# A change to a kernel

A Trainium2 kernel in Tile. Each change is traced through the code before it is run; then its result is given, and at the end why.

## The inputs

From the reference program:

~~~python
D_MODEL = 2048
BATCH = 1
SEQ = 256
DEPTH = 2
RMS_EPS = 1e-6
CONV_WIDTH = 4
LRU_WIDTH = D_MODEL
LRU_BLOCKS = 16
LRU_BLOCK = LRU_WIDTH // LRU_BLOCKS
LRU_C = 8.0
MLSTM_WIDTH = D_MODEL
MLSTM_HEADS = 8
MLSTM_HEAD_DIM = MLSTM_WIDTH // MLSTM_HEADS
MLSTM_QKV_BLOCK = 4
MLSTM_QKV_BLOCKS = MLSTM_WIDTH // MLSTM_QKV_BLOCK
MLSTM_CHUNK = 128
MLSTM_GN_EPS = 1e-6
EVEN_MIX = LRU_WIDTH + MLSTM_WIDTH
RWKV_WIDTH = 2 * D_MODEL
RWKV_HEAD_DIM = 64
RWKV_HEADS = RWKV_WIDTH // RWKV_HEAD_DIM
RWKV_DECAY_RANK = 96
RWKV_A_RANK = 96
RWKV_GN_EPS = 64e-5
kernel_name = 'hybrid_rglru_mlstm_rwkv7'
_first_inputs = setup_inputs
_narrow_inputs = setup_inputs
~~~

The reference program's inputs, by name, type and shape:

~~~text
x: float32 [1, 256, 2048]
l0_norm_pre: float32 [2048]
l0_w_in: float32 [2048, 8192]
l0_lru_conv_w: float32 [4, 2048]
l0_lru_conv_b: float32 [2048]
l0_lru_wa: float32 [16, 128, 128]
l0_lru_ba: float32 [2048]
l0_lru_wx: float32 [16, 128, 128]
l0_lru_bx: float32 [2048]
l0_lru_lambda: float32 [2048]
l0_m_conv_w: float32 [4, 2048]
l0_m_conv_b: float32 [2048]
l0_m_wq: float32 [512, 4, 4]
l0_m_wk: float32 [512, 4, 4]
l0_m_wv: float32 [512, 4, 4]
l0_m_wi: float32 [6144, 8]
l0_m_bi: float32 [8]
l0_m_wf: float32 [6144, 8]
l0_m_bf: float32 [8]
l0_m_skip: float32 [2048]
l0_m_gn: float32 [2048]
l0_w_out: float32 [4096, 2048]
l0_norm_post: float32 [2048]
l1_norm_pre: float32 [2048]
l1_w_in: float32 [2048, 16384]
l1_mu_rkv: float32 [12288]
l1_mu_w: float32 [2048]
l1_mu_a: float32 [2048]
l1_w0: float32 [4096]
l1_w1: float32 [2048, 96]
l1_w2: float32 [96, 4096]
l1_a0: float32 [4096]
l1_a1: float32 [2048, 96]
l1_a2: float32 [96, 4096]
l1_k_k: float32 [4096]
l1_k_a: float32 [4096]
l1_r_k: float32 [64, 64]
l1_gn_g: float32 [4096]
l1_gn_b: float32 [4096]
l1_w_out: float32 [4096, 2048]
l1_norm_post: float32 [2048]
~~~

## The kernel

This version passes the check below. Parts that the changes do not touch are left out, as marked.

~~~python
from contextlib import ExitStack
import concourse.bass as bass
import concourse.tile as tile
from concourse import mybir
from concourse._compat import with_exitstack
F32 = mybir.dt.float32
F32R = mybir.dt.float32r
AF = mybir.ActivationFunctionType
ALU = mybir.AluOpType
ADD, SUB, MUL, MAX, MIN = ALU.add, ALU.subtract, ALU.mult, ALU.max, ALU.min
P = 128
T = 256
D = 2048
KD = D // P
MIX = 2 * D
KM = MIX // P
EPS = 1e-6
GN0_EPS = 1e-6
GN1_EPS = 64e-5
# ... lines 20 to 28 left out
    at, out = 0, {}
# ... lines 30 to 32 left out
    return out, at
O0, NV0 = _offsets(V0)
O1, NV1 = _offsets(V1)
# ... lines 36 to 48 stand in the diff
    def add(self, gen, lane=0):
        if not self.lanes[lane]:
            self.ready[lane] = max(self.ready[lane], self.now)
        self.lanes[lane].append(gen)
        return gen
    def advance(self, i):
        try:
# ... lines 56 to 61 stand in the diff
        for i, q in enumerate(self.lanes):
            while q and self.ready[i] <= self.now:
                self.advance(i)
    def pending(self, gen):
        return any(gen in q for q in self.lanes)
# ... lines 67 to 72 stand in the diff
    def __init__(self, tc, eng):
        self.tc, self.eng, self.last = tc, eng, None
    def _chain(self, r):
        ins = getattr(r, "ins", r)
        if self.last is not None:
            self.tc.add_manual_dep(ins, self.last.name, mybir.DependencyInfo(
                mybir.DependencyClass.NoSync, mybir.DependencyReason.DATA), reason="order")
        self.last = ins
        return r
    def matmul(self, *a, **k):
        return self._chain(self.eng.matmul(*a, **k))
    def transpose(self, **k):
        return self._chain(self.eng.transpose(**k))
@with_exitstack
def two_layers(ctx, tc, x, gpost, cst, selc, v0, v1, w_in0, w_out0, w_in1, w_out1, lruw, qkvw,
               wif, gbias, lora1, lora2, out, dbg=None):
# ... lines 89 to 95 stand in the diff
    hp = ctx.enter_context(tc.tile_pool(name="hp", bufs=8))
    yp = ctx.enter_context(tc.tile_pool(name="yp", bufs=8))
    wp = ctx.enter_context(tc.tile_pool(name="wp", bufs=2))
    sp = ctx.enter_context(tc.tile_pool(name="small", bufs=2))
    pg = ctx.enter_context(tc.tile_pool(name="pg", bufs=4, space=PS))
    pm = ctx.enter_context(tc.tile_pool(name="pm", bufs=4, space=PS))
    dr = ctx.enter_context(tc.tile_pool(name="dr", bufs=1, space=bass.MemoryType.DRAM))
    def gbank():
        return pg.tile([P, 512], F32, name="gb", tag="gb")
# ... lines 105 to 113 stand in the diff
    x1d = dr.tile([4, P, 2, 512], F32, name="x1d")
    def activ(o, i, f, scale=1.0, bias=0.0, acc=None):
        if acc is None:
            act.activation(out=o, in_=i, func=f, scale=scale, bias=bias)
        else:
            act.activation(out=o, in_=i, func=f, scale=scale, bias=bias, accum_out=acc)
    vref = {}
    def vs0(name, i):
        return vref[0][:, O0[name][0] + i:O0[name][0] + i + 1]
    def va0(name):
        return vref[0][:, O0[name][0]:O0[name][0] + O0[name][1]]
    def split_w(raw, w=512):
        hi = wp.tile([P, 2, 512], F32R, name="whi", tag="whi", bufs=HI_BUFS)
        lo = wp.tile([P, 2, 512], F32R, name="wlo", tag="wlo", bufs=LO_BUFS)
        with tc.high_priority(offset=AHEAD):
            act.copy(hi[:, :, 0:w], raw[:, :, 0:w])
            dve.tensor_tensor(lo[:, :, 0:w], raw[:, :, 0:w], hi[:, :, 0:w].bitcast(F32), SUB)
        return hi, lo
    def load_w(src):
        raw = wp.tile([P, 2, 512], F32, name="raw", tag="raw", bufs=RAW_BUFS)
        nc.sync.dma_start(raw, src.rearrange("p (k f) -> p k f", k=2))
        return raw
    def in_mms(banks, hi, lo, pc, npieces, h, nft, rate):
        def mm(part, kk, f, hx, first=False, last=False):
            pe.matmul(banks[f // 2][:, (f % 2) * T:(f % 2 + 1) * T], lhsT=part[:, kk, f * P:(f + 1) * P], rhs=hx,
                      start=first, stop=last, skip_group_check=True)
        hs = [tuple(t[:, (2 * pc + kk) % 4, :] for t in h[(2 * pc + kk) // 4]) for kk in range(2)]
        for kk in range(2):
# ... lines 142 to 151 left out
    def in_proj(wsrc, h, rate):
        banks = [gbank(), gbank()]
        for pc in range(8):
            raw = load_w(wsrc[pc])
            hi, lo = split_w(raw)
            in_mms(banks, hi, lo, pc, 8, h, 4, rate)
        return banks
    def half(banks, f):
        return banks[f // 2][:, (f % 2) * T:(f % 2 + 1) * T]
    def split_y(src, yl):
        yh = hp.tile([P, 4, T], F32R, name="yh", tag="hp")
# ... lines 163 to 182 stand in the diff
            for pc in range(14):
                piece(c, pc, pair[c])
        wv_.drain()
        finish()
        for c in range(2):
            for pc in range(14, 16):
                piece(c, pc, pair[c])
# ... lines 190 to 218 stand in the diff
                    activ(hh[:, i, :], bf, AF.Copy, scale=g(4 * c + i))
                    dve.scalar_tensor_tensor(hl[:, i, :], bf, g(4 * c + i), hh[:, i, :].bitcast(F32), MUL, SUB)
            h.append((hh, hl))
        return h
    def conv(o, u, w, b):
        activ(o, u, AF.Identity, scale=w[3], bias=b)
# ... lines 225 to 238 left out
    def silu2(banks, sz):
        for b in range(2):
            bk = banks[b].rearrange("p (a t) -> p a t", a=2)
            s = sz[:, 2 * b:2 * b + 2, :]
# ... lines 243 to 286 stand in the diff
        gbs = c0.tile([8, 2], F32, name="gbs")
        nc.sync.dma_start(vec1, v1)
        d0 = c0.tile([P, 8, 16], F32, name="d0")
# ... lines 290 to 385 left out
        gt = c0.tile([8, 8, T], F32, name="gt")
        gf, gi, e, r1, r2, r3, aj, Mt = (gt[:, i, :] for i in range(8))
        aT = c0.tile([P, 4, 8], F32, name="aT")
        def gates():
            gs = s0.tile([40, T], F32, name="gs", tag="gs", bufs=1)
            act.copy(gs, gacc[64:104, :])
            dve.tensor_tensor(gs, gs, gacc[0:40, :], ADD)
            act.copy(gf, gs[32:40, :])
            dve.tensor_scalar(gf, gf, gbs[:, 1:2], None, ADD)
# ... lines 395 to 401 stand in the diff
            onesr = s0.tile([8, T], F32, name="onesr", tag="onesr", bufs=1)
            pool.memset(onesr, 1.0)
            dve.tensor_tensor_scan(r1, onesr, gf, 0.0, MUL, ADD)
# ... lines 405 to 411 stand in the diff
                    pe.transpose(out=b[:, (2 * i + tt) * 8:(2 * i + tt + 1) * 8], in_=src[:, tt * P:(tt + 1) * P], identity=ident[0:8, 0:8])
            dve.tensor_copy(aT[:, 0:2, :], b[:, 0:16].rearrange("p (a h) -> p a h", a=2))
            activ(aT[:, 2:4, :], b[:, 16:32].rearrange("p (a h) -> p a h", a=2), AF.Exp, scale=-1.0)
# ... lines 415 to 429 stand in the diff
            pe.matmul(nb[1][:, 0:257], lhsT=Dt[:, T:384], rhs=vtok[:, 1, hd, :], start=False, stop=True)
            st = s0.tile([P, 2, 6], F32, name="st", tag="st")
            mv = s0.tile([P, 2, 2], F32, name="mv", tag="mv")
# ... lines 433 to 454 left out
            for f in range(2):
                i = 2 * hd + f
                xm2 = xm2s[i // 4][:, i % 4, :]
                sk = s0.tile([P, T], F32, name="sk", tag="sk")
                activ(sk, xm2, AF.Copy, scale=hskip[:, i:i + 1])
                dve.scalar_tensor_tensor(xm2, b[:, f * T:(f + 1) * T], vs0("gn", i), sk, MUL, ADD)
# ... lines 461 to 467 stand in the diff
                b = mbank()
                pe.matmul(b[:, 0:T], lhsT=lwv[:, f, 0, :], rhs=yc[:, f, :], start=True, stop=True, skip_group_check=True)
                pe.matmul(b[:, T:2 * T], lhsT=lwv[:, f, 1, :], rhs=yc[:, f, :], start=False, stop=True, skip_group_check=True)
# ... lines 471 to 489 left out
        for c in range(4):
            banks = in_proj(w_in0[(8 + c) * 8:(9 + c) * 8], h, L0A / 10)
            wv_.drain(prev)
# ... lines 493 to 498 left out
        for c in range(4):
# ... lines 500 to 502 left out
            if c == 0:
                wv_.drain(prev)
# ... lines 505 to 511 left out
            banks = in_proj(w_in0[(4 + c) * 8:(5 + c) * 8], h, L0B / 10)
            wv_.drain(g1_)
# ... lines 514 to 518 left out
        for c in range(4):
            banks = in_proj(w_in0[(12 + c) * 8:(13 + c) * 8], h, L0B / 10)
            wv_.drain(heads[c])
            sz = t4("sz")
            silu2(banks, sz)
            ys = xm2s[c]
# ... lines 525 to 527 left out
            for i in range(8):
                nc.sync.dma_start(dbg["y0"][:, 4 * i:4 * i + 4, :], y0[i])
        def get_y(g):
# ... lines 531 to 550 stand in the diff
                nc.sync.dma_start(dbg["h1l"][:, 4 * c:4 * c + 4, :], h[c][1].bitcast(F32))
    with ExitStack() as l1:
        c1 = l1.enter_context(tc.tile_pool(name="c1", bufs=1))
        g1 = l1.enter_context(tc.tile_pool(name="g1", bufs=1))
# ... lines 555 to 557 left out
        def vs(name, i):
            return vec1[:, O1[name][0] + i:O1[name][0] + i + 1]
        def va(name):
            return vec1[:, O1[name][0]:O1[name][0] + O1[name][1]]
        def gt(name, tag, shape=(4, T), dt=F32, bufs=1):
            return g1.tile([P, *shape], dt, name=name, tag=tag, bufs=bufs)
        def t4(name, shape=(4, T), dt=F32, parts=P):
            return g1.tile([parts, *shape], dt, name=name, tag="t4", bufs=T1_BUFS)
# ... lines 566 to 578 left out
            dve.tensor_copy(zA[lo_], va("kk")[lo_])
            dve.tensor_copy(zB[hi_], va("kk")[hi_])
        tables()
        hid = c1.tile([96, 2, T], F32, name="hid")
        def loras():
            banks = [gbank(), gbank()]
            for pc in range(8):
                raw = wp.tile([P, 2, 512], F32, name="raw", tag="raw", bufs=RAW_BUFS)
# ... lines 587 to 593 left out
                hi, lo = split_w(wb, 384)
# ... lines 595 to 605 left out
        def shifted(banks, sec, g, o):
            for f in range(4):
                i = sec * 32 + 4 * g + f
                u = half(banks, f)
# ... lines 610 to 617 stand in the diff
            for f in range(4):
                i = 4 * g + f
                b = mbank()
# ... lines 621 to 625 left out
                yield 0.9
            dve.tensor_scalar(th, th, 1.0, None, ADD)
            for f in range(4):
# ... lines 629 to 639 stand in the diff
            for f in range(4):
                activ(sq[:, f, :], kt[:, f, :], AF.Square, scale=vs("kk", 4 * g + f))
            yield 2.4
            b = mbank()
            for f in range(4):
                for cp in range(2):
# ... lines 646 to 652 stand in the diff
                    dve.tensor_scalar(Gn[64 * hd:64 * hd + 64, :, par::2], bv[64 * par:64 * par + 64, :, :, hd], 1e-24, -2.0, MAX, MUL)
# ... lines 654 to 659 stand in the diff
            dve.tensor_tensor(kP, kt, iP, MUL)
            for f in range(4):
                i = 4 * g + f
                dve.scalar_tensor_tensor(AR[:, f, :, 0:64], c4(kt[:, f, :]), vs("kk", i), Pe[:, 4 * f:4 * f + 4, 0:64], MUL, MUL)
                for half_, s_, b_, z_ in ((0, sA, bA, zA), (1, sB, bB, zB)):
                    xx = g1.tile([P, T], F32, name="xx", tag="xx", bufs=3)
                    zz = g1.tile([P, T], F32, name="zz", tag="xx", bufs=3)
                    activ(xx, fa[:, f, :], AF.Identity, scale=col(s_, i), bias=col(b_, i))
                    activ(zz, kP[:, f, :], AF.Copy, scale=col(z_, i))
# ... lines 669 to 681 stand in the diff
                ab = [mbank(), mbank()]
                for c in range(4):
                    for hd in range(2):
                        hr = slice(64 * hd, 64 * hd + 64)
                        pe.matmul(ab[hd][:, 128 * c:128 * c + 128], lhsT=BK[hr, f, c, :], rhs=AR[hr, f, c, :],
                                  start=(c == 0), stop=True, skip_group_check=True)
                b = mbank()
                for c in range(4):
                    pe.transpose(out=b[:, c * P:(c + 1) * P], in_=BK[:, f, c, :], identity=ident)
# ... lines 691 to 709 stand in the diff
            pool.memset(Tf[:, 0:1024:33], 1.0)
            for q in range(2):
                qs = slice(32 * q, 32 * q + 32)
                dve.transpose(out=Ab[qs].rearrange("p i j -> p (i j)"), in_=Am[qs, 32 * q:32 * q + 32, :])
# ... lines 714 to 723 stand in the diff
                qs = slice(32 * q, 32 * q + 32)
                dve.transpose(out=TT[qs, :, 32 * q:32 * q + 32].rearrange("p m i -> p i m"), in_=Tb[qs])
                yield 1.2
# ... lines 727 to 732 stand in the diff
                zb = mbank()
                for m in ms:
                    pe.matmul(zb[32:64, 32 * (m % 16):32 * (m % 16) + 32], lhsT=Amm[0:32, m, 32:64], rhs=ZT[0:32, m, :],
                              start=(m % 16 == 0), stop=True, skip_group_check=True)
                act.copy(ZT[32:64, 16 * hf:16 * hf + 16, :], zb[32:64, :].rearrange("p (m c) -> p m c", m=16))
                yield 1.0
                tb = mbank()
                for m in ms:
                    pe.matmul(tb[0:32, 32 * (m % 16):32 * (m % 16) + 32], lhsT=ZT[32:64, m, :], rhs=TT[32:64, m, 32:64],
                              start=(m % 16 == 0), stop=True, skip_group_check=True)
                act.copy(TT[0:32, 16 * hf:16 * hf + 16, 32:64], tb[0:32, :].rearrange("p (m c) -> p m c", m=16))
                yield 1.0
            TTv = TT.rearrange("p (f h c) i -> p f h c i", f=4, h=2)
            act.copy(TTv[64:128, :, 0, :, :].rearrange("p f c i -> p f (c i)"), TTv[0:64, :, 1, :, :].rearrange("p f c i -> p f (c i)"))
# ... lines 747 to 770 stand in the diff
                    for hd in range(2):
                        os = slice(64 * (1 - hd), 64 * (1 - hd) + 64)
                        act.copy(UV[os, 2 * cp + ev, :, hd, :], bv[rs, :, hd, :])
# ... lines 774 to 788 stand in the diff
                for f in range(4):
                    for hd in range(2):
                        hr = slice(64 * hd, 64 * hd + 64)
                        kr = slice(0, P) if c else slice(64 * (1 - hd), 64 * (1 - hd) + 64)
# ... lines 793 to 798 left out
                for f in range(4):
                    for hd in range(2):
                        hr = slice(64 * hd, 64 * hd + 64)
                        pe.matmul(ub[hr, f * 64:(f + 1) * 64], lhsT=TTv[hr, f, 0, c, :], rhs=Ws[hr, f, :],
                                  start=(f == 0), stop=True, skip_group_check=True)
                for hd in range(2):
                    hr = slice(64 * hd, 64 * hd + 64)
# ... lines 806 to 808 left out
                Sp = St
                if c < 3:
                    sb = mbank()
                    for f in range(4):
                        for hd in range(2):
                            hr = slice(64 * hd, 64 * hd + 64)
# ... lines 815 to 823 left out
                        dve.tensor_tensor(Sn, sv, pcb, MUL)
                    for hd in range(2):
                        hr = slice(64 * hd, 64 * hd + 64)
# ... lines 827 to 920 stand in the diff
            for c in range(4):
                nc.sync.dma_start(xa[:, c, :, :], x1d[c])
                x1t[c] = xa[:, c, :, :]
        ogt = []
# ... lines 925 to 940 stand in the diff
        w.reshape(k // 256, 2, 128, n // 512, 512).transpose(3, 0, 2, 1, 4).reshape(-1, 128, 1024))
def _layout(np, a):
# ... lines 943 to 945 left out
    cst = np.zeros((128, NC), f)
# ... lines 947 to 954 left out
    sel = np.zeros((8, 8, 128), f)
# ... lines 956 to 975 left out
    gpost = np.stack([np.broadcast_to(a[n].reshape(4, 1, 512), (4, 128, 512)) for n in ("l0_norm_post", "l1_norm_post")])
# ... lines 977 to 983 left out
def kernel(**inputs):
# ... lines 985 to 992 left out
    for name, arr in zip(_NAMES, _layout(_np, a)):
        arr = _np.ascontiguousarray(arr)
        arrays[f"in_{name}_dram"] = arr
        args.append(nc.dram_tensor(f"in_{name}_dram", arr.shape, _mybir.dt.from_np(arr.dtype), kind="ExternalInput").ap())
    args.append(nc.dram_tensor("out_0_dram", (256, 2048), _mybir.dt.from_np(_np.dtype("float32")), kind="ExternalOutput").ap())
# ... lines 998 to 1002 left out
~~~

## The check

Each version is built for the chip and then run in the instruction-level simulator with its race detector on. The run must end, and the outputs must be finite and agree with the reference within bounds. A version can fail by a data race, a semaphore race, a deadlock, NaN or inf, wrong values, a read of memory that it has not written, or a refusal by the build. The simulator fills memory that was never written with NaN and refuses most reads of bytes that still belong to an earlier tile. Tile gives a tile its slot at its first write; tiles of one tag take their slots in the order in which the code first writes them, while other ready work may be reordered; a deadlock over slots is found when the kernel is built.

## Change 1, to the kernel above

~~~diff
--- before.py
+++ after.py
@@ -36,13 +36,15 @@
 C_ID, C_RM, C_RST, C_S2, C_BIG, C_BLK, C_BO = 0, 128, 256, 512, 514, 642, 674
 NC1, NC = 514, 802
 RAW_BUFS, HI_BUFS, LO_BUFS = 3, 2, 2
-T0_BUFS, T1_BUFS = 10, 4
+T0_BUFS, T1_BUFS = 9, 3
 AHEAD, RATE1 = 1000, 10
 RK, RR, RV, RZ, L0A, L0B = 10, 10, 10, 10, 10, 10
-PZ, PT, PY, PW, PU = 0, 0, 0, 0, 0
+PZ, IV = 10, 21
+DBG, NLAST = 0, 2
 ORDER = 1
 class Weave:
-    def __init__(self, lanes):
+    def __init__(self, tc, lanes):
+        self.tc = tc
         self.lanes = [[] for _ in range(lanes)]
         self.ready = [0.0] * lanes
         self.now = 0.0
@@ -56,6 +58,8 @@
             w = next(self.lanes[i][0])
             self.ready[i] = max(self.ready[i], self.now - 1.0) + (0.5 if w is None else w)
         except StopIteration:
+            if DBG:
+                print("end", self.lanes[i][0].__name__, round(self.now, 1))
             self.lanes[i].pop(0)
     def tick(self, dt):
         self.now += dt
@@ -67,6 +71,8 @@
     def drain(self, gen=None):
         while any(self.lanes) if gen is None else self.pending(gen):
             t = min(r for q, r in zip(self.lanes, self.ready) if q)
+            if DBG:
+                print("drain", gen.__name__ if gen else None, round(self.now, 1), [[x.__name__ for x in q] for q in self.lanes])
             self.now = max(self.now, t)
             self.tick(0.0)
 class InOrder:
@@ -89,7 +95,7 @@
     nc = tc.nc
     act, dve, pool, pe = nc.scalar, nc.vector, nc.gpsimd, nc.tensor
     PS = bass.MemoryType.PSUM
-    wv_ = Weave(3)
+    wv_ = Weave(tc, 3)
     if ORDER:
         pe = InOrder(tc, pe)
     base = ctx.enter_context(tc.tile_pool(name="base", bufs=1))
@@ -105,9 +111,9 @@
     def mbank():
         return pm.tile([P, 512], F32, name="mb", tag="mb")
     cs = base.tile([P, NC1], F32, name="cs")
-    nc.sync.dma_start(cs, cst[:, 0:NC1])
     ident = cs[:, C_ID:C_ID + 128]
-    bonesr = base.tile([P, P], F32R, name="bonesr")
+    bones = base.tile([P, P], F32, name="bones")
+    centre = base.tile([P, P], F32, name="centre")
     vec1 = base.tile([P, NV1], F32, name="vec1")
     mhalf = base.tile([P, 16], F32, name="mhalf")
     pool.memset(mhalf, -0.5)
@@ -163,20 +169,22 @@
         act.copy(yh, src)
         dve.tensor_tensor(yl, src, yh.bitcast(F32), SUB)
         return yh, yl
-    def out_proj(wsrc, get_y, evac, rate, finish):
+    def out_proj(wsrc, get_y, evac, rate, finish, after):
         ys = {}
-        def piece(c, pc, banks):
+        def mm(c, pc, hi, lo, part, kk, tt, bank):
+            k = 2 * pc + kk
+            pe.matmul(bank, lhsT=ys[k // 4][part % 2][:, k % 4, tt * P:(tt + 1) * P], rhs=(hi, hi, lo)[part][:, kk, :],
+                      start=(k == 0 and part == 0), stop=(k == KM - 1 and part == 2))
+        def weights(c, pc):
             if pc // 2 not in ys:
                 ys[pc // 2] = get_y(pc // 2)
-            raw = load_w(wsrc[c * 16 + pc])
-            hi, lo = split_w(raw)
+            return split_w(load_w(wsrc[c * 16 + pc]))
+        def piece(c, pc, banks):
+            hi, lo = weights(c, pc)
             for part in range(3):
                 for kk in range(2):
-                    k = 2 * pc + kk
-                    yy = ys[k // 4][part % 2][:, k % 4, :]
                     for tt in range(2):
-                        pe.matmul(banks[tt], lhsT=yy[:, tt * P:(tt + 1) * P], rhs=(hi, hi, lo)[part][:, kk, :],
-                                  start=(k == 0 and part == 0), stop=(k == KM - 1 and part == 2))
+                        mm(c, pc, hi, lo, part, kk, tt, banks[tt])
                     wv_.tick(0.44 * rate)
         pair = [[gbank(), gbank()] for _ in range(2)]
         for c in range(2):
@@ -190,29 +198,45 @@
             evac(c, pair[c])
         for c in range(2, 4):
             banks = [gbank(), gbank()]
-            for pc in range(16):
+            split = 16 - NLAST if c == 3 else 16
+            for pc in range(split):
                 piece(c, pc, banks)
-            evac(c, banks)
+            if c == 2:
+                evac(c, banks)
+                continue
+            last = [(pc, *weights(c, pc)) for pc in range(split, 16)]
+            for tt in range(2):
+                for pc, hi, lo in last:
+                    for part in range(3):
+                        for kk in range(2):
+                            mm(c, pc, hi, lo, part, kk, tt, banks[tt])
+                with tc.high_priority(offset=2 * AHEAD):
+                    evac(c, banks, (tt,))
+                    after(tt)
     def rstd(ss):
-        ms = sp.tile([P, 2], F32, name="ms", tag="ms")
+        ms = sp.tile([P, 1], F32, name="ms", tag="ms")
         dve.tensor_reduce(ms, ss, mybir.AxisListType.X, ADD)
         dve.tensor_scalar(ms, ms, 1.0 / D, EPS, MUL, ADD)
-        rs = sp.tile([P, 2], F32, name="rs", tag="rs")
-        pool.tensor_tensor(rs, ms, mhalf[:, 0:2], ALU.pow)
+        rs = sp.tile([P, 1], F32, name="rs", tag="rs")
+        pool.tensor_tensor(rs, ms, mhalf[:, 0:1], ALU.pow)
         return rs
-    def to_features(xs, rs, g):
+    def sums(n):
+        return [sp.tile([P, 4], F32, name=f"{n}{tt}", tag=f"{n}{tt}") for tt in range(2)]
+    def scale(ss):
+        d = sp.tile([P, P], F32, name="dg", tag="dg")
+        dve.tensor_scalar(d, ident, rstd(ss), None, MUL)
+        return d
+    def to_features(xs, dg, g):
         h = []
         for c in range(4):
-            for tt in range(2):
-                dve.tensor_scalar(xs[c][:, tt, :], xs[c][:, tt, :], rs[:, tt:tt + 1], None, MUL)
             hh = hp.tile([P, 4, T], F32R, name="hh", tag="hp")
             hl = hp.tile([P, 4, T], F32R, name="hl", tag="hp")
             for f2 in range(2):
                 b = mbank()
-                for f in range(2):
-                    for tt in range(2):
-                        pe.transpose(out=b[:, f * T + tt * P:f * T + (tt + 1) * P],
-                                     in_=xs[c][:, tt, (2 * f2 + f) * P:(2 * f2 + f + 1) * P], identity=ident)
+                for tt in range(2):
+                    for f in range(2):
+                        pe.matmul(b[:, f * T + tt * P:f * T + (tt + 1) * P], lhsT=xs[c][:, tt, (2 * f2 + f) * P:(2 * f2 + f + 1) * P],
+                                  rhs=dg[tt], start=(tt == 0 and f == 0), stop=True, skip_group_check=True)
                 for f in range(2):
                     i = 2 * f2 + f
                     bf = b[:, f * T:(f + 1) * T]
@@ -243,44 +267,47 @@
             activ(s, bk, AF.Tanh, scale=0.5)
             dve.scalar_tensor_tensor(s, s, 1.0, bk, ADD, MUL)
     def residual(layer, tile_of):
-        ss = sp.tile([P, 2, 4], F32, name="ss", tag="ss")
-        og = []
-        def evac(c, banks):
-            gp = tile_of("gp")
-            nc.sync.dma_start(gp[:, 0, :], gpost[layer, c])
-            o = tile_of("og")
-            sc = gp[:, 1, :]
-            for tt in range(2):
-                activ(sc, banks[tt], AF.Square, acc=ss[:, tt, c:c + 1])
-                dve.tensor_tensor(o[:, tt, :], banks[tt], gp[:, 0, :], MUL)
-            og.append(o)
+        ss = sums("sq")
+        og, gps = [], []
+        def evac(c, banks, tts=(0, 1)):
+            if len(og) == c:
+                gps.append(tile_of("gp"))
+                nc.sync.dma_start(gps[c][:, 0, :], gpost[layer, c])
+                og.append(tile_of("og"))
+            for tt in tts:
+                activ(gps[c][:, 1, :], banks[tt], AF.Square, acc=ss[tt][:, c:c + 1])
+                dve.tensor_tensor(og[c][:, tt, :], banks[tt], gps[c][:, 0, :], MUL)
         return ss, og, evac
     with ExitStack() as l0:
         c0 = l0.enter_context(tc.tile_pool(name="c0", bufs=1))
-        cs0 = c0.tile([P, NC - NC1], F32, name="cs0")
-        nc.sync.dma_start(cs0, cst[:, NC1:NC])
-        bigm = cs0[:, 0:128]
-        blk = cs0[:, 128:160]
-        act.copy(bonesr, cs0[:, 160:288])
-        vec0 = vref[0] = c0.tile([P, NV0], F32, name="vec0")
         tp = l0.enter_context(tc.tile_pool(name="t0", bufs=T0_BUFS))
         s0 = l0.enter_context(tc.tile_pool(name="s0", bufs=2))
         def t4(name):
             return tp.tile([P, 4, T], F32, name=name, tag="t4")
         def t5(name):
             return tp.tile([P, 2, 512], F32, name=name, tag="t4")
-        ss = sp.tile([P, 2, 4], F32, name="ss", tag="ss")
-        xs = []
-        for c in range(4):
-            xq = t5("xq")
-            nc.sync.dma_start(xq, x[:, c * 512:(c + 1) * 512].rearrange("(a p) d -> p a d", p=P))
-            xs.append(xq)
+        def load_x(name):
+            xs = []
+            for c in range(4):
+                xs.append(t5(name))
+                nc.sync.dma_start(xs[c], x[:, c * 512:(c + 1) * 512].rearrange("(a p) d -> p a d", p=P))
+            return xs
+        xs = load_x("xq")
+        nc.sync.dma_start(cs, cst[:, 0:NC1])
+        cs0 = c0.tile([P, NC - NC1], F32, name="cs0")
+        nc.sync.dma_start(cs0, cst[:, NC1:NC])
+        bigm = cs0[:, 0:128]
+        blk = cs0[:, 128:160]
+        act.copy(bones, cs0[:, 160:288])
+        dve.scalar_tensor_tensor(centre, bones, -1.0 / 64.0, ident, MUL, ADD)
+        vec0 = vref[0] = c0.tile([P, NV0], F32, name="vec0")
         nc.sync.dma_start(vec0, v0)
+        ss = sums("s0")
         for c in range(4):
             sq = t5("sq")
             for tt in range(2):
-                activ(sq[:, tt, :], xs[c][:, tt, :], AF.Square, acc=ss[:, tt, c:c + 1])
-        h = to_features(xs, rstd(ss), lambda i: vs0("pre", i))
+                activ(sq[:, tt, :], xs[c][:, tt, :], AF.Square, acc=ss[tt][:, c:c + 1])
+        h = to_features(xs, [scale(ss[tt]) for tt in range(2)], lambda i: vs0("pre", i))
         wiff = c0.tile([P, 48, 40], F32, name="wif")
         qkvs = c0.tile([P, 4, 16, 4], F32, name="qkvs")
         sel = c0.tile([8, 8, P], F32, name="sel")
@@ -395,7 +422,7 @@
             dve.tensor_scalar(r1, gf, -1.0, None, MUL)
             dve.tensor_tensor(e, gf, r1, MAX)
             activ(e, e, AF.Exp, scale=-1.0)
-            yield 1.5
+            yield 4.0
             lp = log1p_of(e, (r1, r2, r3))
             dve.scalar_tensor_tensor(gf, gf, 0.0, lp, MIN, SUB)
             yield 4.5
@@ -405,7 +432,7 @@
             dve.scalar_tensor_tensor(aj, gs[0:8, :], gbs[:, 0:1], r1, ADD, SUB)
             dve.tensor_tensor_scan(Mt, aj, aj, 0.0, MAX, MAX)
             dve.tensor_tensor(r2, r1, Mt, ADD)
-            yield 5.0
+            yield 7.0
             b = mbank()
             for i, src in enumerate((aj, r2)):
                 for tt in range(2):
@@ -415,15 +442,14 @@
             yield 1.2
         def head(hd):
             b = mbank()
-            pe.matmul(b[:, 0:T], lhsT=sel[:, hd, :], rhs=Mt, start=True, stop=False, skip_group_check=True)
-            pe.matmul(b[:, T:T + P], lhsT=sel[:, hd, :], rhs=Mt[:, P:T], start=False, stop=False, skip_group_check=True)
-            pe.matmul(b[:, 0:P], lhsT=ident, rhs=bigm, start=False, stop=False, skip_group_check=True)
-            pe.matmul(b[:, T:T + P], lhsT=ident, rhs=bigm, start=False, stop=True, skip_group_check=True)
+            pe.matmul(b[:, 0:T], lhsT=sel[:, hd, :], rhs=Mt, start=True, stop=True, skip_group_check=True)
             Dt = s0.tile([P, 384], F32, name="Dt", tag="Dt")
-            activ(Dt[:, 0:T], b[:, 0:T], AF.Exp, scale=-1.0, bias=aT[:, 0, hd:hd + 1])
-            activ(Dt[:, T:384], b[:, T:384], AF.Exp, scale=-1.0, bias=aT[:, 1, hd:hd + 1])
+            Dm = s0.tile([P, 2, P], F32, name="Dm", tag="Dm", bufs=1)
+            dve.tensor_tensor(Dm, b[:, 0:T].rearrange("p (a t) -> p a t", a=2), bigm.unsqueeze(1).broadcast_to([P, 2, P]), ADD)
+            for src, o, j in ((Dm[:, 0, :], 0, 0), (b[:, P:T], P, 0), (Dm[:, 1, :], T, 1)):
+                activ(Dt[:, o:o + P], src, AF.Exp, scale=-1.0, bias=aT[:, j, hd:hd + 1])
             dve.tensor_tensor(Dt, Dt, S[:, hd, :], MUL)
-            yield 2.5
+            yield 6.5
             nb = [mbank(), mbank()]
             pe.matmul(nb[0][:, 0:257], lhsT=Dt[:, 0:P], rhs=vtok[:, 0, hd, :], start=True, stop=True)
             pe.matmul(nb[1][:, 0:257], lhsT=Dt[:, P:T], rhs=vtok[:, 0, hd, :], start=True, stop=False)
@@ -461,7 +487,7 @@
             yield 1.2
         def lru(c, yc, lw, res):
             lwv = lw.rearrange("p a t -> p (a t)").rearrange("p (n g j) -> p n g j", n=4, g=2)
-            yield 2.5
+            yield 4.5
             thr, thi, a_, ts = t4("thr"), t4("thi"), t4("a_"), t4("ts")
             for f in range(4):
                 i = 4 * c + f
@@ -531,20 +557,16 @@
             yl = tp.tile([P, 4, T], F32R, name="yl0", tag="t4") if g == 0 else yp.tile([P, 4, T], F32R, name="yl", tag="yp")
             return split_y(y0[g], yl)
         ss, og, evac = residual(0, t5)
-        out_proj(w_out0, get_y, evac, 0, lambda: None)
-        xs = []
-        for c in range(4):
-            xq = t5("xr")
-            nc.sync.dma_start(xq, x[:, c * 512:(c + 1) * 512].rearrange("(a p) d -> p a d", p=P))
-            xs.append(xq)
-        rs = rstd(ss)
-        ss = sp.tile([P, 2, 4], F32, name="ss", tag="ss")
-        for c in range(4):
-            for tt in range(2):
-                dve.scalar_tensor_tensor(xs[c][:, tt, :], og[c][:, tt, :], rs[:, tt:tt + 1], xs[c][:, tt, :], MUL, ADD)
-                activ(og[c][:, tt, :], xs[c][:, tt, :], AF.Square, acc=ss[:, tt, c:c + 1])
-            nc.sync.dma_start(x1d[c], xs[c])
-        h = to_features(xs, rstd(ss), lambda i: vec1[:, O1["pre"][0] + i:O1["pre"][0] + i + 1])
+        ss1, xs, dg = sums("s1"), [], []
+        def after(tt):
+            rs = rstd(ss[tt])
+            for c in range(4):
+                dve.scalar_tensor_tensor(xs[c][:, tt, :], og[c][:, tt, :], rs, xs[c][:, tt, :], MUL, ADD)
+                activ(og[c][:, tt, :], xs[c][:, tt, :], AF.Square, acc=ss1[tt][:, c:c + 1])
+                nc.sync.dma_start(x1d[c, :, tt, :], xs[c][:, tt, :])
+            dg.append(scale(ss1[tt]))
+        out_proj(w_out0, get_y, evac, 0, lambda: xs.extend(load_x("xr")), after)
+        h = to_features(xs, dg, lambda i: vec1[:, O1["pre"][0] + i:O1["pre"][0] + i + 1])
         if dbg is not None and "h1" in dbg:
             for c in range(4):
                 nc.sync.dma_start(dbg["h1"][:, 4 * c:4 * c + 4, :], h[c][0].bitcast(F32))
@@ -610,8 +632,13 @@
                 activ(o[:, f, :], u, AF.Copy, scale=col(omu, i))
                 dve.scalar_tensor_tensor(o[:, f, 1:T], u[:, 0:T - 1], vs("mu", i), o[:, f, 1:T], MUL, ADD)
         c4 = lambda t: t.rearrange("p (c t) -> p c t", t=64)
+        def until(gen):
+            while wv_.pending(gen):
+                yield 0.44
         def prep(g, st):
             kt = st["k"]
+            if g == 0:
+                yield 4.0
             l2 = wp.tile([P, 2, 512], F32, name="raw", tag="raw", bufs=RAW_BUFS)[0:96]
             nc.sync.dma_start(l2, lora2[:, g, :, :])
             th, fa = t4("th"), t4("fa")
@@ -629,11 +656,11 @@
                 dve.tensor_tensor_scan(th[:, f, :], rst, th[:, f, :], 0.0, MUL, ADD)
             yield 3.2
             Pe = gt("Pe", "Pe", (16, 65))
-            iP = gt("iP", "iP")
+            iP = t4("iP")
             pool.memset(Pe[:, :, 0:1], 1.0)
             activ(Pe[:, :, 1:65], th.rearrange("p f t -> p (f t)").rearrange("p (c t) -> p c t", t=64), AF.Exp, scale=-0.5 * C_DEC)
             activ(iP, th, AF.Exp, scale=0.5 * C_DEC)
-            PC = gt("PC", "PC", (4, 4))
+            PC = gt("PC", "PC", (4, 4), bufs=2)
             dve.tensor_copy(PC, Pe[:, :, 64:65].rearrange("p (f c) o -> p f (c o)", f=4))
             yield 2.2
             sq = t4("sq")
@@ -646,7 +673,7 @@
                     n = (2 * f + cp) * 2
                     pe.matmul(b[:, n:n + 2], lhsT=sq[:, f, cp * P:(cp + 1) * P], rhs=sel2,
                               start=(n == 0), stop=True, skip_group_check=True)
-            Gn = gt("Gn", "Gn", (4, 4))
+            Gn = gt("Gn", "Gn", (4, 4), bufs=2)
             bv = b[:, 0:16].rearrange("p (f c h) -> p f c h", f=4, c=2)
             for par in range(2):
                 for hd in range(2):
@@ -654,6 +681,8 @@
             Gf = Gn.rearrange("p a b -> p (a b)")
             dve.reciprocal(Gf, Gf)
             yield 1.0
+            if g:
+                yield from until(val[g - 1])
             AR = gt("AR", "AR", (4, 4, 128))
             BK = gt("BK", "b8", (4, 4, 128))
             kP = t4("kP")
@@ -669,13 +698,36 @@
                     dve.tensor_tensor(BK[:, f, :, 64 * half_:64 * half_ + 64], c4(xx), c4(zz), MUL)
                     yield 0.6
             st.update(Pe=Pe, PC=PC, Gn=Gn, AR=AR, BK=BK)
+        def blocks(g, st):
+            AR, BK, Gn = st["AR"], st["BK"], st["Gn"]
+            yield 3.5
+            Aab = g1.tile([64, 4, 2, 4, 64], F32, name="Aab", tag="c8")
+            for f2 in range(2):
+                b = mbank()
+                for f in range(2):
+                    for c in range(4):
+                        for hd in range(2):
+                            hr = slice(64 * hd, 64 * hd + 64)
+                            n = (f * 4 + c) * 64
+                            pe.matmul(b[hr, n:n + 64], lhsT=BK[hr, 2 * f2 + f, c, 64 * hd:64 * hd + 64], rhs=AR[hr, 2 * f2 + f, c, 0:64],
+                                      start=(n == 0), stop=True, skip_group_check=True)
+                yield 0.5
+                for hd in range(2):
+                    hr = slice(64 * hd, 64 * hd + 64)
+                    dve.tensor_tensor(Aab[:, 2 * f2:2 * f2 + 2, hd, :, :], b[hr].rearrange("p (f c i) -> p f c i", f=2, c=4),
+                                      Gn[hr, 2 * f2:2 * f2 + 2, :].unsqueeze(3).broadcast_to([64, 2, 4, 64]), MUL)
+                    yield 0.9
+            st["Aab"] = Aab
         def scores(g, st):
-            rt, AR, BK, Pe, Gn = st["r"], st["AR"], st["BK"], st["Pe"], st["Gn"]
+            rt, AR, BK, Pe = st["r"], st["AR"], st["BK"], st["Pe"]
+            yield 1.0
             for f in range(4):
                 dve.tensor_tensor(AR[:, f, :, 64:128], c4(rt[:, f, :]), Pe[:, 4 * f:4 * f + 4, 1:65], MUL)
                 yield 0.5
+            yield 1.0
+            Rc = gt("Rc", "Rc", (4, 4, 64))
+            act.copy(Rc, AR[:, :, :, 64:128])
             At = gt("At", "At", (4, 2, 4, 128))
-            Aab = g1.tile([64, 4, 2, 4, 64], F32, name="Aab", tag="c8")
             BKt = gt("BKt", "BKt", (4, 4, 128))
             rm4 = rmask.unsqueeze(1).broadcast_to([P, 4, 128])
             for f in range(4):
@@ -691,19 +743,18 @@
                 yield 0.2
                 for hd in range(2):
                     v = ab[hd].rearrange("p (c j) -> p c j", c=4)
-                    hr = slice(64 * hd, 64 * hd + 64)
-                    dve.tensor_tensor(Aab[:, f, hd, :, :], v[hr, :, 0:64], Gn[hr, f, :].unsqueeze(2).broadcast_to([64, 4, 64]), MUL)
                     dve.tensor_tensor(At[:, f, hd, :, :], v, rm4, MUL)
-                    yield 1.0
+                    yield 0.9
                 act.copy(BKt[:, f, :, :], b.rearrange("p (c j) -> p c j", c=4))
             for hd in range(2):
                 hr = slice(64 * hd, 64 * hd + 64)
                 act.copy(At[hr, :, hd, :, 0:64], AR[hr, :, :, 0:64])
                 yield 0.5
-            st.update(At=At, Aab=Aab, BKt=BKt)
+            st.update(At=At, BKt=BKt, Rc=Rc)
         def inverse(g, st):
             Aab = st["Aab"]
-            Ab, Tb, tm = t4("Ab", (32, 32), parts=64), t4("Tb", (32, 32), parts=64), t4("tm", (31, 32), parts=64)
+            Ab, Tb = t4("Ab", (32, 32), parts=64), t4("Tb", (32, 32), parts=64)
+            tf = g1.tile([64, T], F32, name="tf", tag="xx", bufs=3)
             Am = Aab.rearrange("p f h c i -> p i (f h c)")
             Tf = Tb.rearrange("p i c -> p (i c)")
             pool.memset(Tf, 0.0)
@@ -714,10 +765,12 @@
                 yield 1.2
             for j in range(31):
                 n, w = 31 - j, j + 1
-                dve.tensor_tensor(tm[:, 0:n, 0:w], Ab[:, j + 1:32, j:j + 1].broadcast_to([64, n, w]),
-                                  Tb[:, j:j + 1, 0:w].broadcast_to([64, n, w]), MUL)
-                dve.tensor_tensor(Tb[:, j + 1:32, 0:w], Tb[:, j + 1:32, 0:w], tm[:, 0:n, 0:w], ADD)
-                yield 0.36 + 2 * n * w / 960.0
+                tm = tf[:, 0:n * w].rearrange("p (i c) -> p i c", c=w)
+                dve.tensor_tensor(tm, Ab[:, j + 1:32, j:j + 1].broadcast_to([64, n, w]), Tb[:, j:j + 1, 0:w].broadcast_to([64, n, w]), MUL)
+                dve.tensor_tensor(Tb[:, j + 1:32, 0:w], Tb[:, j + 1:32, 0:w], tm, ADD)
+                yield (0.36 + 2 * n * w / 960.0) * IV / 10
+            if g:
+                yield from until(rec[g - 1])
             TT = gt("TT", "TT", (32, 64))
             pool.memset(TT[32:64, :, 0:32], 0.0)
             for q in range(2):
@@ -727,6 +780,7 @@
             ZT = t4("ZT", (32, 32), parts=64)
             dve.transpose(out=ZT[0:32].rearrange("p m c -> p c m"), in_=Tb[0:32].rearrange("p i c -> p c i"))
             yield 1.8
+            yield PZ / 10
             Amm = Aab.rearrange("p f h c i -> p (f h c) i")
             for hf in range(2):
                 ms = range(16 * hf, 16 * hf + 16)
@@ -747,24 +801,21 @@
             yield 0.5
             st["T"] = TTv
         def values(g, st):
-            AR, BK, vt = st["AR"], st["BK"], st["v"]
-            bi = t4("bi")
-            for f in range(4):
-                i = 4 * g + f
-                for hd in range(2):
-                    hr = slice(64 * hd, 64 * hd + 64)
-                    dve.scalar_tensor_tensor(c4(bi[hr, f, :]), AR[hr, f, :, 64:128], vs("rk", i)[hr],
-                                             BK[hr, f, :, 64 * (1 - hd):64 * (1 - hd) + 64], MUL, MUL)
-                yield 0.8
-            bh, bl = t4("bh", dt=F32R), t4("bl", dt=F32R)
-            act.copy(bh, bi)
-            dve.tensor_tensor(bl, bi, bh.bitcast(F32), SUB)
-            yield 2.2
-            UV = gt("UV", "b8", (4, 4, 2, 64))
+            Rc, BK, vt = st["Rc"], st["BK"], st["v"]
+            bi = gt("bi", "kr")
+            for hd in range(2):
+                hr = slice(64 * hd, 64 * hd + 64)
+                dve.tensor_tensor(bi[hr].rearrange("p f (c t) -> p (f c) t", t=64), Rc[hr].rearrange("p f c t -> p (f c) t"),
+                                  BK[hr, :, :, 64 * (1 - hd):64 * (1 - hd) + 64].rearrange("p f c t -> p (f c) t"), MUL)
+                yield 1.9
+            for f in range(4):
+                activ(bi[:, f, :], bi[:, f, :], AF.Copy, scale=vs("rk", 4 * g + f))
+            yield 1.0
+            UV = gt("UV", "UV", (4, 4, 2, 64))
             for cp in range(2):
                 b = mbank()
                 for f in range(4):
-                    pe.transpose(out=b[:, f * P:(f + 1) * P], in_=vt[:, f, cp * P:(cp + 1) * P], identity=ident)
+                    pe.matmul(b[:, f * P:(f + 1) * P], lhsT=vt[:, f, cp * P:(cp + 1) * P], rhs=centre, start=(f == 0), stop=True, skip_group_check=True)
                 bv = b.rearrange("p (f h v) -> p f h v", f=4, h=2)
                 for ev in range(2):
                     rs = slice(64 * ev, 64 * ev + 64)
@@ -774,15 +825,17 @@
                 yield 1.2
             for f2 in range(2):
                 b = mbank()
-                for n, t in enumerate((bh, bl)):
-                    pe.matmul(b, lhsT=bonesr, rhs=t[:, 2 * f2:2 * f2 + 2, :].rearrange("p a t -> p (a t)"), start=(n == 0), stop=(n == 1))
+                pe.matmul(b, lhsT=bones, rhs=bi[:, 2 * f2:2 * f2 + 2, :].rearrange("p a t -> p (a t)"), start=True, stop=True)
                 v2 = vt[:, 2 * f2:2 * f2 + 2, :]
                 dve.tensor_tensor(v2, v2, b.rearrange("p (a t) -> p a t", a=2), MUL)
                 yield 0.8
             st["UV"] = UV
         def recur(g, st):
-            At, BKt, UV, AR, Gn, PC, TTv = (st[n] for n in ("At", "BKt", "UV", "AR", "Gn", "PC", "T"))
-            Yb = [mbank(), mbank()]
+            yield from until(st["inv"])
+            At, BKt, UV, Rc, Gn, PC, TTv = (st[n] for n in ("At", "BKt", "UV", "Rc", "Gn", "PC", "T"))
+            vt = st["v"]
+            Yn = gt("Yn", "Yn", (2, 4, 2, 64))
+            Yb = None
             St = None
             for c in range(4):
                 wb = mbank()
@@ -827,94 +880,97 @@
                         act.copy(UV[hr, c + 1, :, hd, :], Sn[hr])
                     St = Sn
                     yield 2.4
+                if c % 2 == 0:
+                    Yb = [mbank(), mbank()]
+                cr = [slice(64 * ((c + hd) % 2), 64 * ((c + hd) % 2) + 64) for hd in range(2)]
                 for f in range(4):
                     for hd in range(2):
-                        o = Yb[hd][64 * (c % 2):64 * (c % 2) + 64, (c // 2) * 256 + f * 64:(c // 2) * 256 + (f + 1) * 64]
-                        pe.matmul(o, lhsT=At[:, f, hd, c, 64:128], rhs=UV[:, c, f, hd, :], start=(c < 2 and f == 0),
+                        pe.matmul(Yb[hd][cr[hd], f * 64:(f + 1) * 64], lhsT=At[:, f, hd, c, 64:128],
+                                  rhs=UV[:, c, f, hd, :], start=(f == 0),
                                   stop=(c == 0), skip_group_check=True)
                 yield 0.2
                 if c:
                     for f in range(4):
                         for hd in range(2):
                             hr = slice(64 * hd, 64 * hd + 64)
-                            o = Yb[hd][64 * (c % 2):64 * (c % 2) + 64, (c // 2) * 256 + f * 64:(c // 2) * 256 + (f + 1) * 64]
-                            pe.matmul(o, lhsT=AR[hr, f, c, 64:128], rhs=Sp[hr, f, :], start=False, stop=True, skip_group_check=True)
+                            pe.matmul(Yb[hd][cr[hd], f * 64:(f + 1) * 64], lhsT=Rc[hr, f, c, :],
+                                      rhs=Sp[hr, f, :], start=False, stop=True, skip_group_check=True)
                     yield 0.2
-            Yn = gt("Yn", "c8", (2, 4, 2, 64))
-            yo, vr = [], []
-            for hd in range(2):
-                yv = Yb[hd].rearrange("p (n v) -> p n v", v=64)
-                mn = sp.tile([P, 8], F32, name="mn", tag="mn")
-                dve.tensor_reduce(mn, yv, mybir.AxisListType.X, ADD)
-                dve.tensor_scalar(mn, mn, 1.0 / 64.0, None, MUL)
-                yo.append(Yn[:, :, :, hd, :].rearrange("p a f v -> p (a f) v"))
-                dve.tensor_tensor(yo[hd], yv, mn.unsqueeze(2).broadcast_to([P, 8, 64]), SUB)
-                yield 1.5
-            for hd in range(2):
-                yq = t4("yq", (8, 64))
-                activ(yq, yo[hd], AF.Square)
-                vr.append(sp.tile([P, 8], F32, name="vr", tag="vr"))
-                dve.tensor_reduce(vr[hd], yq, mybir.AxisListType.X, ADD)
-                dve.tensor_scalar(vr[hd], vr[hd], 1.0 / 64.0, GN1_EPS, MUL, ADD)
-                pool.tensor_tensor(vr[hd], vr[hd], mhalf[:, 0:8], ALU.pow)
-                yield 1.0
-            for hd in range(2):
-                dve.tensor_tensor(yo[hd], yo[hd], vr[hd].unsqueeze(2).broadcast_to([P, 8, 64]), MUL)
-            yield 2.0
-            yT = t4("yT")
-            vt = st["v"]
-            for f2 in range(2):
+                if c == 1:
+                    nm = wv_.add(norm(0, Yb, Yn, Yn[:, 1]), 2)
+            yT = gt("yT", "Rc", (2, 4, P))
+            yield from until(nm)
+            yield from norm(1, Yb, Yn, yT[:, 1].rearrange("p f (h v) -> p f h v", h=2))
+            for cc in range(2):
                 b = mbank()
-                for f in range(2):
-                    for cp in range(2):
-                        pe.transpose(out=b[:, f * T + cp * P:f * T + (cp + 1) * P],
-                                     in_=Yn[:, cp, 2 * f2 + f, :, :].rearrange("p h v -> p (h v)"), identity=ident)
-                for f in range(2):
-                    i = 4 * g + 2 * f2 + f
-                    activ(yT[:, 2 * f2 + f, :], b[:, f * T:(f + 1) * T], AF.Identity, scale=vs("gg", i), bias=vs("gb", i))
-                yield 0.7
-            dve.tensor_tensor(yT, yT, vt, ADD)
+                for f in range(4):
+                    pe.transpose(out=b[:, f * P:(f + 1) * P], in_=Yn[:, cc, f, :, :].rearrange("p h v -> p (h v)"), identity=ident)
+                for f in range(4):
+                    activ(yT[:, cc, f, :], b[:, f * P:(f + 1) * P], AF.Identity, scale=vs("gg", 4 * g + f), bias=vs("gb", 4 * g + f))
+                dve.tensor_tensor(yT[:, cc], yT[:, cc], vt[:, :, cc * P:(cc + 1) * P], ADD)
+                yield 1.3
             st["y"] = yT
-            yield 1.2
-        y1 = {}
+        def norm(cc, Yb, Yn, yq):
+            yo = Yn[:, cc].rearrange("p f h v -> p (f h) v")
+            yb = [b[:, 0:256].rearrange("p (f v) -> p f v", v=64) for b in Yb]
+            act.copy(Yn[:, cc, :, 0, :], yb[0])
+            for i, o in ((slice(64, 128), slice(0, 64)), (slice(0, 64), slice(64, 128))):
+                act.copy(Yn[o, cc, :, 1, :], yb[1][i])
+            yq = yq.rearrange("p f h v -> p (f h) v")
+            activ(yq, yo, AF.Square)
+            yield 1.8
+            vr = sp.tile([P, 8], F32, name="vr", tag="vr")
+            dve.tensor_reduce(vr, yq, mybir.AxisListType.X, ADD)
+            dve.tensor_scalar(vr, vr, 1.0 / 64.0, GN1_EPS, MUL, ADD)
+            pool.tensor_tensor(vr, vr, mhalf[:, 0:8], ALU.pow)
+            yield 1.8
+            dve.tensor_tensor(yo, yo, vr.unsqueeze(2).broadcast_to([P, 8, 64]), MUL)
+            yield 1.5
+        y1, rec, val, ys_ = {}, {}, {}, {}
         def final(g, st):
             zt = st["z"]
             if g < NG - 1:
                 y = yp.tile([P, 4, T], F32, name="y", tag="yp")
             else:
                 y = zt
-            dve.scalar_tensor_tensor(y, st["y"], 0.5, zt, MUL, MUL)
-            y1[g] = y
+            for cc in range(2):
+                ts = slice(cc * P, (cc + 1) * P)
+                dve.scalar_tensor_tensor(y[:, :, ts], st["y"][:, cc], 0.5, zt[:, :, ts], MUL, MUL)
+            ys_[g] = y
             yield 1.2
-        pr = None
         for g in range(NG):
             st = {}
             banks = in_proj(w_in1[(8 + g) * 8:(9 + g) * 8], h, RK / 10)
+            if g:
+                wv_.drain(val[g - 1])
             st["k"] = gt("kt", "kr")
             shifted(banks, 1, g, st["k"])
             if g == 0:
                 loras()
             pp = wv_.add(prep(g, st))
-            banks = in_proj(w_in1[(16 + g) * 8:(17 + g) * 8], h, RV / 10)
-            if pr is not None:
-                wv_.drain(pr)
-            st["v"] = gt("vt", "vt")
-            shifted(banks, 2, g, st["v"])
+            wv_.add(blocks(g, st))
+            st["inv"] = wv_.add(inverse(g, st))
             banks = in_proj(w_in1[g * 8:(g + 1) * 8], h, RR / 10)
             wv_.drain(pp)
             st["r"] = gt("rt", "kr")
             shifted(banks, 0, g, st["r"])
-            for part in (scores, values, inverse, recur):
-                pr = wv_.add(part(g, st))
+            wv_.add(scores(g, st), 1)
             banks = in_proj(w_in1[(24 + g) * 8:(25 + g) * 8], h, RZ / 10)
+            if g:
+                wv_.drain(y1[g - 1])
             st["z"] = gt("zt", "zt")
             silu2(banks, st["z"])
-            wv_.add(final(g, st))
+            banks = in_proj(w_in1[(16 + g) * 8:(17 + g) * 8], h, RV / 10)
+            st["v"] = gt("vt", "vt")
+            shifted(banks, 2, g, st["v"])
+            val[g] = wv_.add(values(g, st), 1)
+            rec[g] = wv_.add(recur(g, st), 1)
+            y1[g] = wv_.add(final(g, st), 1)
         def get_y(g):
             if g == NG - 1:
                 wv_.drain()
             yl = yp.tile([P, 4, T], F32R, name="yl", tag="yp")
-            return split_y(y1[g], yl)
+            return split_y(ys_[g], yl)
         x1t = {}
         def finish():
             xa = gt("xa", "At", (4, 2, 512))
@@ -925,16 +981,19 @@
         def tile_of(name):
             if name == "gp":
                 return gt("gp", "kr", (2, 512))
-            ogt.append(t4("og", (2, 512)))
-            return ogt[-1]
+            if not ogt:
+                for tag in ("AR", "b8"):
+                    pair = gt("og", tag, (2, 2, 512))
+                    ogt.extend([pair[:, 0], pair[:, 1]])
+            return ogt.pop(0) if len(ogt) > 1 else ogt[0]
         ss, og, evac = residual(1, tile_of)
-        out_proj(w_out1, get_y, evac, RATE1 / 10, finish)
-        rs = rstd(ss)
-        for c in range(4):
-            for tt in range(2):
+        def after(tt):
+            rs = rstd(ss[tt])
+            for c in range(4):
                 xo = x1t[c][:, tt, :]
-                dve.scalar_tensor_tensor(xo, og[c][:, tt, :], rs[:, tt:tt + 1], xo, MUL, ADD)
+                dve.scalar_tensor_tensor(xo, og[c][:, tt, :], rs, xo, MUL, ADD)
                 nc.sync.dma_start(out[tt * P:(tt + 1) * P, c * 512:(c + 1) * 512], xo)
+        out_proj(w_out1, get_y, evac, RATE1 / 10, finish, after)
 def _pack_w(np, w):
     k, n = w.shape
     return np.ascontiguousarray(
~~~

### Trace

1. Hunks in order.
- Constants: `T0_BUFS` 10→9, `T1_BUFS` 4→3, `NLAST=2`, pacing values.
- `Weave`: `tc` argument, `DBG` prints (off).
- `cs` load moved; `bonesr` becomes F32 `bones`; new `centre`.
- `out_proj`: the last two pieces of `c==3` run per `tt`; new `after`; tags raw, whi, wlo.
- `rstd`, `sums`, `scale` (tag dg, 2 slots); `to_features` uses a matmul with `dg`.
- `residual`: `gps`, `og` kept per `c`.
- Layer 0 start: `load_x` first, then constants.
- `gates`, `lru`: yields only. `head`: mask added on VectorE through `Dm`.
- Layer 0 end: `xr` loaded in `finish`; `after` stores `x1d`.
- `prep`: `iP` joins t4; `PC`, `Gn` get 2 slots; `until(val)`.
- New `blocks` (c8); `scores` adds `Rc`; `inverse` uses `tf` in xx.
- `values`: `bi` in kr, `UV` in its own tag, `centre`.
- `recur`, `norm`, `final`: new `Yb` layout, `yT` in Rc.
- Layer 1 loop reordered over three lanes; `og` from AR and b8.

2. Moved constants. `cs` is loaded before `centre` reads `ident`. `bones` is written by `act.copy(bones, cs0[:, 160:288])` before `centre` reads it. `vec1` is still loaded in layer 0. Each has its writer first.

3. `out_proj` tail. `last` holds pieces 14 and 15 together: two whi and two wlo tiles against `HI_BUFS, LO_BUFS = 2, 2`, which fits. For each `tt`, `stop` falls at k=31, part 2. Every bank still gets all 32×3 matmuls.

4. Layer 0 t4 count, 9 slots, in `out_proj`. Live at `finish`: `yl0` (1), `xr` (4), plus any `y0` tile in t4. All eight `get_y` calls are issued by c=0, pc=14, so `y0` tiles free once split. `finish` precedes `get_y(7)`, but those slots do not block the matmuls: `yl0` and `xr` make 5. Then og0..og3 and the gps arrive. `yl0` is read until c=3, pc=1. At `evac(2)`: `yl0`, 4 `xr`, og0, og1, og2, gp2 = 9, with gp0 and gp1 freed by their own evacuations. At `evac(1)`: 1+4+og0+og1+gp1 = 8. At `evac(3)`: 4+4+gp3 = 9, with `yl0` gone. The count is exact and fits. Earlier layer 0 uses of t4 are left out.

5. `to_features`. The product xsᵀ·diag(rs) scales column t by rs[t]. `start` is set only at tt=0, f=0. The Trainium skill, PSUM page, says that this clears the bank's written-bits and later matmuls on disjoint columns overwrite. The columns are 0, 256, 128, 384, each 128 wide, so disjoint. `xs` is no longer scaled in place, so the `x1d` store is unaffected. The tags `ms`, `rs`, `dg` have 2 slots: layer 0 `after(0)` takes rs (freed by four updates), a second rs, and dg0; `after(1)` takes dg1. The opening `dg` pair is long released.

6. `head`. `Dm[:,0]` = b[0:128]+bigm, the middle is b[128:256] unmasked, `Dm[:,1]` = b[128:256]+bigm with bias index 1. This equals the old three blocks. One PSUM input, F32 output in SBUF: legal.

7. Layer 1 t4, 3 slots, lane 0 in issue order. `prep`: th, fa, iP fill three. `sq` takes th's slot after the two Exp reads, which need no later tile. `kP` takes sq's slot; fa and iP stay live until then. `inverse`: Ab, Tb, then ZT. `values` and `recur` no longer use t4 in printed lines. `prep(g+1)` follows `inverse(g)` on lane 0. Three suffice, apart from lines left out (`tables`, `loras`, state tiles).

8. `tf` size: n·w = (31−j)(j+1) peaks at j=15 with 16·16 = 256 = T. It is in bounds. The xx tag is otherwise used only by `prep`, on the same lane.

9. Single-slot tags across lanes.
- kr: kt(g), rt(g) after `drain(pp)`, bi(g) after `scores` on lane 1, kt(g+1) after `drain(val[g])`. Each follows its predecessor's last reader.
- b8, AR: readers are `blocks`, `scores`, `values(g)`. `blocks(g)` precedes `prep(g+1)` on lane 0, and `until(val[g-1])` covers the rest.
- c8: `Aab(g+1)` follows `inverse(g)` on lane 0.
- TT: written after `until(rec[g-1])`.
- Rc: Rc(g), yT(g), Rc(g+1); `scores(g+1)` queues behind `final(g)` on lane 1.
- vt, zt: written after `drain(y1[g-1])`.
- Pe: written in `prep(g+1)`, after `drain(val[g])`, so `scores(g)` has been issued.
- Gn, PC: `recur(g)` overlaps `prep(g+1)`, which needs the 2 slots; `prep(g+2)` follows `drain(val[g+1])`.
- `values(g)` is added after `scores(g)`, whose `st["Rc"]` exists by lane order.

10. PSUM pm, 4 slots. `recur` holds the `Yb` pair over yields, with wb, ub, sb beside it. Lane 0 meanwhile takes banks. `Yb(0)` lives until `norm(0)` copies it, issued on lane 2 in the same tick, and c=2 takes its pair late. `blocks` holds `b` across yields, while `scores` on lane 1 wants three: four in total. With `Yb` plus `blocks`' bank, one slot is left for wb, ub, sb. That works only if each is released before the next is needed, and those lines are left out. TensorE is chained in order, so a deadlock is possible here but not shown.

11. `blocks` values. For hd=0 it takes BK columns 0:64; for hd=1, 64:128. The old code read `v[hr, :, 0:64]`, output rows 64·hd.., which are the same BK columns. `start=(n == 0)` fires once for each hd on separate quadrants. The two hd are different row tiles writing one bank, in different quadrants. The Trainium skill, PSUM page, quotes AWS that different row tiles cannot access one bank at once, and measured the error within a bank × quadrant. Here the quadrants are 0-1 against 2-3, so the measured collision is not met.

12. `Yb` banks. hd=0 writes rows 64·(c%2), hd=1 the opposite half, in separate banks. `start=(f == 0)` clears only those two quadrants; the Rc matmuls then add onto set bits. `norm` swaps hd=1's halves back: c even sits at 64:128 and is copied to 0:64. Token order is restored.

13. Centring. The mean subtraction moves to `centre` = I − bones/64 on v, giving zero-mean v per head, if `bones` is the 64-block ones matrix its old use implies. The state, u and y are linear in v along the value index, so y is zero-mean. The bonus uses uncentred `vt`. Scratch: `norm(0)` squares into `Yn[:,1]`, overwritten by `norm(1)` after `until(nm)`. `norm(1)` squares into `yT[:,1]` after the last Rc matmul, and it is reduced before cc=1 overwrites it.

14. `tile_of("og")`. `ogt` starts with four views; calls pop 0, 1, 2 and the fourth returns `ogt[0]`. Shape 2×2×512×4 = 8 KiB, equal to AR and BK. gp in kr cycles one slot, gp3 living over both `tt`.

15. Space per partition in layer 1: t4 −4 KiB, Rc +4 KiB, UV +8 KiB, Yn +4 KiB, `centre` +0.5 KiB, about +12.5 KiB. The total cannot be formed from the printed lines.

16. Weighing. No printed line shows a certain fault. The possible ones, in order met: refusal for space (step 15), a slot deadlock on pm or t4 (steps 4, 10), a bank conflict in `blocks`. The riskiest new access is the two-row-tile write into one bank, closed by `b[hr, n:n + 64]` keeping each head on its own quadrants. The forecast is a pass, with moderate confidence.

Verdict before the run: it passes the check (chance of passing: 57 in 100).

### Result

The version passed the check.

## Why change 1 passed

A near version deadlocked:

~~~text
DeadlockException: Deadlock detected!
Tile whi_6417 (needed by I-6419, InstTensorCopy from kernel.py::135) is waiting for a slot of tag 'whi' (without tag= or offset=, a tile's tag is its name) of pool 'wp' (bufs=2); all of that tag's slots are held by whi_6405, whi_6411.
Tile raw_6675 (needed by I-6676, InstDMACopy from kernel.py::140) is waiting for a slot of tag 'raw' (without tag= or offset=, a tile's tag is its name) of pool 'wp' (bufs=3); all of that tag's slots are held by raw_6415, raw_6615, raw_6645.
If the tiles on a line above must be live at the same time, raise bufs= for their tag or give some of them another tag.
  line 1057, in kernel: with _tile.TileContext(nc) as tc:
~~~

From that version to this one:

~~~diff
--- before.py
+++ after.py
@@ -41,5 +41,5 @@
 RK, RR, RV, RZ, L0A, L0B = 10, 10, 10, 10, 10, 10
 PZ, IV = 10, 21
-DBG, NLAST = 0, 3
+DBG, NLAST = 0, 2
 ORDER = 1
 class Weave:
~~~

The tightest place is the new tail of `out_proj`. `last = [(pc, *weights(c, pc)) for pc in range(split, 16)]` splits `NLAST` weight pieces before any of their matmuls is issued, and `for tt in range(2): for pc, hi, lo in last` reads every piece once for `tt` 0 and again for `tt` 1. A `whi` or `wlo` tile is therefore released only in the `tt` 1 pass, and `InOrder` chains that pass behind all `tt` 0 matmuls. All `NLAST` pairs must be live together, so the rule, from the code, is `NLAST` ≤ `HI_BUFS` and `LO_BUFS`. With `NLAST` 2, `split` is 14, and pieces 14 and 15 fill the 2 slots of each tag exactly.

The near version has `NLAST` 3: pieces 13, 14 and 15. The message shows `whi_6417` waiting for tag `whi` (bufs=2), held by `whi_6405` and `whi_6411`, likely pieces 13 and 14. Their release needs `tt` 1 matmuls, which queue behind piece 15's `tt` 0 matmuls, which need `whi_6417`. The `raw` line is a consequence: `raw_6415`, likely piece 15's, stays held until that copy runs, and later loads back up behind it. Tile finds this deadlock while building, so no program results.

The trace in hindsight. Step 3 decided it: two `whi` and two `wlo` tiles against 2 slots each. The final weighing ranked other risks above it.

Step 4 holds: `yl0` is last read at part 1 of c=3, pc=1, and `get_y(7)` is issued at c=0, pc=14, after `finish`. Step 15's sum of about +12.5 KiB is false: it omits the 4 KiB freed when `iP` leaves its own tag for `t4`, and the 1 KiB of the two `dg` slots, which gives about +9.5 KiB.

Steps 7, 10, 13 and 15 rested on left-out lines. The pass settles space, the pm and t4 slots, and the centring. Two row tiles writing one bank in `blocks` is not run on a chip, so step 16's "closed" says more than the check shows.

To carry over. When a loop is reordered so that several tiles of one tag are made first and each is read again in a later pass on an in-order engine, count the tiles live together and compare the count with that tag's `bufs`.
